# Attention output tiles moved between PSUM pools with a longer delay before the final transposes, small modulation DMAs moved to the GpSimd queue, and the first background plan shortened

A Trainium2 kernel in Tile, reviewed for correctness before it was run.

## The reference

~~~python
import math
import jax, jax.numpy as jnp
from jax import lax
import numpy as np
D_MODEL = 1024
BATCH = 1
SEQ = 256
DEPTH = 2
N_MIXERS = 2
N_HEADS = 8
HEAD_DIM = D_MODEL // N_HEADS
DIFF_HALF = HEAD_DIM // 2
MOBA_BLOCK = 256
MOBA_TOPK = 3
Q_BLOCK = 128
D_FF = -(-8 * D_MODEL // (3 * 256)) * 256
N_BUCKETS = 32
MAX_EXACT = N_BUCKETS // 2
MAX_DISTANCE = 2048
N_MOBA_LAYERS = (DEPTH + 1) // 2
N_DIFF_LAYERS = DEPTH // 2
RMS_EPS = 1e-6
NEG_INF = -1e30
def rms_norm(x, g):
    x32 = x.astype(jnp.float32)
    y = x32 * lax.rsqrt(jnp.mean(x32 * x32, axis=-1, keepdims=True) + RMS_EPS)
    return (y * g.astype(jnp.float32)).astype(x.dtype)
def t5_bucket(rel):
    n = jnp.maximum(rel, 0)
    nf = jnp.maximum(n, 1).astype(jnp.float32)
    large = MAX_EXACT + (jnp.log(nf / MAX_EXACT) / math.log(MAX_DISTANCE / MAX_EXACT)
                         * (N_BUCKETS - MAX_EXACT)).astype(jnp.int32)
    large = jnp.minimum(large, N_BUCKETS - 1)
    return jnp.where(n < MAX_EXACT, n, large)
def moba_attention(h, w_qkv, w_o, rel_table):
    B, S, _ = h.shape
    pad = (-S) % MOBA_BLOCK
    s_pad = S + pad
    nb = s_pad // MOBA_BLOCK
    nq = s_pad // Q_BLOCK
    k_sel_n = min(MOBA_TOPK, nb)
    q, k, v = jnp.split(h @ w_qkv, 3, axis=-1)
    def heads(t):
        t = t.reshape(B, S, N_HEADS, HEAD_DIM).transpose(0, 2, 1, 3)
        return jnp.pad(t, ((0, 0), (0, 0), (0, pad), (0, 0)))
    q = heads(q) * (HEAD_DIM ** -0.5)
    k, v = heads(k), heads(v)
    k_blk = k.reshape(B, N_HEADS, nb, MOBA_BLOCK, HEAD_DIM)
    v_blk = v.reshape(B, N_HEADS, nb, MOBA_BLOCK, HEAD_DIM)
    k_mean = jnp.mean(k_blk, axis=3)
    q_blocks = q.reshape(B, N_HEADS, nq, Q_BLOCK, HEAD_DIM).transpose(2, 0, 1, 3, 4)
    b_idx = jnp.arange(B)[:, None, None, None]
    h_idx = jnp.arange(N_HEADS)[None, :, None, None]
    table_t = rel_table.T
    def one_block(args):
        qb, qi = args
        q_pos = qi * Q_BLOCK + jnp.arange(Q_BLOCK)
        own = qi // (MOBA_BLOCK // Q_BLOCK)
        gate = jnp.einsum('bhqd,bhnd->bhqn', qb, k_mean).astype(jnp.float32)
        gate = jnp.where(jnp.arange(nb) < own, gate, NEG_INF)
        _, sel = lax.top_k(gate, k_sel_n)
        slot_valid = jnp.repeat(jnp.arange(k_sel_n) < own, MOBA_BLOCK)
        k_sel = k_blk[b_idx, h_idx, sel].reshape(B, N_HEADS, Q_BLOCK, k_sel_n * MOBA_BLOCK, HEAD_DIM)
        v_sel = v_blk[b_idx, h_idx, sel].reshape(B, N_HEADS, Q_BLOCK, k_sel_n * MOBA_BLOCK, HEAD_DIM)
        k_pos_sel = (sel[..., None] * MOBA_BLOCK + jnp.arange(MOBA_BLOCK)).reshape(
            B, N_HEADS, Q_BLOCK, k_sel_n * MOBA_BLOCK)
        bias_sel = table_t[h_idx, t5_bucket(q_pos[None, None, :, None] - k_pos_sel)]
        s_sel = jnp.einsum('bhqd,bhqkd->bhqk', qb, k_sel).astype(jnp.float32) + bias_sel.astype(jnp.float32)
        s_sel = jnp.where(slot_valid, s_sel, NEG_INF)
        k_own = lax.dynamic_slice_in_dim(k, own * MOBA_BLOCK, MOBA_BLOCK, axis=2)
        v_own = lax.dynamic_slice_in_dim(v, own * MOBA_BLOCK, MOBA_BLOCK, axis=2)
        k_pos_own = own * MOBA_BLOCK + jnp.arange(MOBA_BLOCK)
        rel_own = q_pos[:, None] - k_pos_own[None, :]
        bias_own = jnp.moveaxis(rel_table[t5_bucket(rel_own)], -1, 0)
        s_own = jnp.einsum('bhqd,bhkd->bhqk', qb, k_own).astype(jnp.float32) + bias_own[None].astype(jnp.float32)
        s_own = jnp.where(rel_own >= 0, s_own, NEG_INF)
        p = jax.nn.softmax(jnp.concatenate([s_sel, s_own], axis=-1), axis=-1).astype(v.dtype)
        n_sel = k_sel_n * MOBA_BLOCK
        return (jnp.einsum('bhqk,bhqkd->bhqd', p[..., :n_sel], v_sel)
                + jnp.einsum('bhqk,bhkd->bhqd', p[..., n_sel:], v_own))
    o = lax.map(one_block, (q_blocks, jnp.arange(nq)))
    o = o.transpose(1, 0, 3, 2, 4).reshape(B, s_pad, D_MODEL)[:, :S]
    return o @ w_o
def diff_attention(h, w_qkv, w_o, lam, subln_g, rel_table, layer_idx):
    B, S, _ = h.shape
    nq = S // Q_BLOCK
    lambda_init = 0.8 - 0.6 * math.exp(-0.3 * layer_idx)
    q, k, v = jnp.split(h @ w_qkv, 3, axis=-1)
    q = q.reshape(B, S, N_HEADS, 2, DIFF_HALF).transpose(0, 2, 3, 1, 4) * (DIFF_HALF ** -0.5)
    k = k.reshape(B, S, N_HEADS, 2, DIFF_HALF).transpose(0, 2, 3, 1, 4)
    v = v.reshape(B, S, N_HEADS, HEAD_DIM).transpose(0, 2, 1, 3)
    lam32 = lam.astype(jnp.float32)
    lam_full = (jnp.exp(jnp.sum(lam32[0] * lam32[1])) - jnp.exp(jnp.sum(lam32[2] * lam32[3]))
                + lambda_init)
    q_blocks = q.reshape(B, N_HEADS, 2, nq, Q_BLOCK, DIFF_HALF).transpose(3, 0, 1, 2, 4, 5)
    k_pos = jnp.arange(S)
    def one_block(args):
        qb, qi = args
        q_pos = qi * Q_BLOCK + jnp.arange(Q_BLOCK)
        rel = q_pos[:, None] - k_pos[None, :]
        bias = jnp.moveaxis(rel_table[t5_bucket(rel)], -1, 0)
        s = jnp.einsum('bhcqd,bhckd->bhcqk', qb, k).astype(jnp.float32) + bias[None, :, None].astype(jnp.float32)
        s = jnp.where(rel >= 0, s, NEG_INF)
        p = jax.nn.softmax(s, axis=-1)
        a = p[:, :, 0] - lam_full * p[:, :, 1]
        return jnp.einsum('bhqk,bhkd->bhqd', a.astype(v.dtype), v)
    o = lax.map(one_block, (q_blocks, jnp.arange(nq)))
    o = o.transpose(1, 2, 0, 3, 4).reshape(B, N_HEADS, S, HEAD_DIM)
    o = rms_norm(o, subln_g) * (1.0 - lambda_init)
    o = o.transpose(0, 2, 1, 3).reshape(B, S, D_MODEL)
    return o @ w_o
def swiglu(h, w_in, w_out):
    g, u = jnp.split(h @ w_in, 2, axis=-1)
    return (jax.nn.silu(g) * u) @ w_out
def first_inputs(seed: int = 0) -> dict:
    key = jax.random.key(seed)
    ks = jax.random.split(key, 16)
    f32 = jnp.float32
    D = D_MODEL
    return {
        "x": jax.random.normal(ks[0], (BATCH, SEQ, D), f32),
        "c": jax.random.normal(ks[1], (BATCH, D), f32),
        "rel_bias": 0.5 * jax.random.normal(ks[2], (N_BUCKETS, N_HEADS), f32),
        "ada_w": jax.random.normal(ks[3], (DEPTH, D, 6 * D), f32) * D ** -0.5,
        "ada_b": 0.01 * jax.random.normal(ks[4], (DEPTH, 6 * D), f32),
        "norm_g": 1.0 + 0.1 * jax.random.normal(ks[5], (DEPTH, 4, D), f32),
        "moba_w_qkv": jax.random.normal(ks[6], (N_MOBA_LAYERS, D, 3 * D), f32) * D ** -0.5,
        "moba_w_o": jax.random.normal(ks[7], (N_MOBA_LAYERS, D, D), f32) * D ** -0.5,
        "diff_w_qkv": jax.random.normal(ks[8], (N_DIFF_LAYERS, D, 3 * D), f32) * D ** -0.5,
        "diff_w_o": jax.random.normal(ks[9], (N_DIFF_LAYERS, D, D), f32) * D ** -0.5,
        "diff_lambda": 0.1 * jax.random.normal(ks[10], (N_DIFF_LAYERS, 4, DIFF_HALF), f32),
        "diff_subln_g": 1.0 + 0.1 * jax.random.normal(ks[11], (N_DIFF_LAYERS, HEAD_DIM), f32),
        "ffn_w_in": jax.random.normal(ks[12], (DEPTH, D, 2 * D_FF), f32) * D ** -0.5,
        "ffn_w_out": jax.random.normal(ks[13], (DEPTH, D_FF, D), f32) * D_FF ** -0.5,
    }
def first_block(x, c, rel_bias, ada_w, ada_b, norm_g, moba_w_qkv, moba_w_o, diff_w_qkv, diff_w_o,
              diff_lambda, diff_subln_g, ffn_w_in, ffn_w_out):
    c_act = jax.nn.silu(c)
    for i in range(DEPTH):
        mod = (c_act @ ada_w[i] + ada_b[i])[:, None, :]
        sh_a, sc_a, g_a, sh_f, sc_f, g_f = jnp.split(mod, 6, axis=-1)
        h = rms_norm(x, norm_g[i, 0]) * (1.0 + sc_a) + sh_a
        if i % N_MIXERS == 0:
            y = moba_attention(h, moba_w_qkv[i // 2], moba_w_o[i // 2], rel_bias)
        else:
            y = diff_attention(h, diff_w_qkv[i // 2], diff_w_o[i // 2], diff_lambda[i // 2],
                               diff_subln_g[i // 2], rel_bias, i)
        x = x + g_a * rms_norm(y, norm_g[i, 1])
        h = rms_norm(x, norm_g[i, 2]) * (1.0 + sc_f) + sh_f
        x = x + g_f * rms_norm(swiglu(h, ffn_w_in[i], ffn_w_out[i]), norm_g[i, 3])
    return x
DEPTH_2 = 1
N_MIXERS_2 = 3
CONF_CONV_WIDTH = 31
POOL_WINDOWS = (2, 4, 8, 16)
POOL_GROUPS = len(POOL_WINDOWS)
POOL_GROUP_DIM = D_MODEL // POOL_GROUPS
SHORT_CONV_WIDTH = 3
FFN_CONV_WIDTH = 3
D_FF_2 = 2816
LN_EPS = 1e-5
N_A = (DEPTH_2 + N_MIXERS_2 - 1) // N_MIXERS_2
N_B = (DEPTH_2 + N_MIXERS_2 - 2) // N_MIXERS_2
N_C = (DEPTH_2 + N_MIXERS_2 - 3) // N_MIXERS_2
def rmsnorm(x, g):
    x32 = x.astype(jnp.float32)
    y = x32 * lax.rsqrt(jnp.mean(x32 * x32, axis=-1, keepdims=True) + RMS_EPS)
    return y.astype(x.dtype) * g
def layernorm(x, g, b):
    x32 = x.astype(jnp.float32)
    mu = jnp.mean(x32, axis=-1, keepdims=True)
    var = jnp.mean(jnp.square(x32 - mu), axis=-1, keepdims=True)
    y = (x32 - mu) * lax.rsqrt(var + LN_EPS)
    return y.astype(x.dtype) * g + b
def causal_dwconv(x, w):
    k, ch = w.shape
    return lax.conv_general_dilated(
        x, w[:, None, :].astype(x.dtype), window_strides=(1,), padding=[(k - 1, 0)],
        dimension_numbers=("NWC", "WIO", "NWC"), feature_group_count=ch)
def conformer_conv_module(h, w1, b1, dw_w, dw_b, ln_g, ln_b, w2, b2):
    u = h @ w1 + b1
    a, gt = jnp.split(u, 2, axis=-1)
    u = a * jax.nn.sigmoid(gt)
    u = causal_dwconv(u, dw_w) + dw_b
    u = jax.nn.silu(layernorm(u, ln_g, ln_b))
    return u @ w2 + b2
def pooling_mixer(h, group_w, group_b, ch_scale):
    bsz, t_len, d = h.shape
    h32 = h.astype(jnp.float32)
    cs = jnp.cumsum(h32, axis=1)
    pos = jnp.arange(1, t_len + 1, dtype=jnp.float32)[None, :, None]
    means = []
    for g, w in enumerate(POOL_WINDOWS):
        csg = cs[..., g * POOL_GROUP_DIM:(g + 1) * POOL_GROUP_DIM]
        prev = jnp.pad(csg, ((0, 0), (w, 0), (0, 0)))[:, :t_len]
        means.append((csg - prev) / jnp.minimum(pos, float(w)))
    pooled = (jnp.concatenate(means, axis=-1) - h32).astype(h.dtype)
    pooled = pooled.reshape(bsz, t_len, POOL_GROUPS, POOL_GROUP_DIM)
    mixed = jnp.einsum("btgc,gcd->btgd", pooled, group_w).reshape(bsz, t_len, d)
    return (mixed + group_b) * ch_scale
def short_conv_mixer(h, w_in, w_conv, w_out):
    bcx = h @ w_in
    gb, gc, v = jnp.split(bcx, 3, axis=-1)
    return (gb * causal_dwconv(gc * v, w_conv)) @ w_out
def conv_ffn(h, w_up, dw_w, dw_b, w_down):
    u = causal_dwconv(h @ w_up, dw_w) + dw_b
    gt, v = jnp.split(u, 2, axis=-1)
    return (jax.nn.silu(gt) * v) @ w_down
def second_inputs(seed: int = 0) -> dict:
    key = jax.random.key(seed)
    ks = iter(jax.random.split(key, 40))
    d, f = D_MODEL, D_FF_2
    def nrm(shape, scale):
        return scale * jax.random.normal(next(ks), shape, jnp.float32)
    def gain(shape):
        return 1.0 + nrm(shape, 0.05)
    return {
        "x": nrm((BATCH, SEQ, d), 1.0),
        "c": nrm((BATCH, d), 1.0),
        "mod_w": nrm((DEPTH_2, d, 6 * d), 0.5 * d ** -0.5),
        "mod_b": nrm((DEPTH_2, 6 * d), 0.02),
        "norm_pre_mix": gain((DEPTH_2, d)),
        "norm_post_mix": gain((DEPTH_2, d)),
        "norm_pre_ffn": gain((DEPTH_2, d)),
        "norm_post_ffn": gain((DEPTH_2, d)),
        "a_pw1_w": nrm((N_A, d, 2 * d), d ** -0.5),
        "a_pw1_b": nrm((N_A, 2 * d), 0.02),
        "a_dw_w": nrm((N_A, CONF_CONV_WIDTH, d), CONF_CONV_WIDTH ** -0.5),
        "a_dw_b": nrm((N_A, d), 0.02),
        "a_ln_g": gain((N_A, d)),
        "a_ln_b": nrm((N_A, d), 0.02),
        "a_pw2_w": nrm((N_A, d, d), d ** -0.5),
        "a_pw2_b": nrm((N_A, d), 0.02),
        "b_group_w": nrm((N_B, POOL_GROUPS, POOL_GROUP_DIM, POOL_GROUP_DIM), POOL_GROUP_DIM ** -0.5),
        "b_group_b": nrm((N_B, d), 0.02),
        "b_scale": gain((N_B, d)),
        "c_in_w": nrm((N_C, d, 3 * d), d ** -0.5),
        "c_conv_w": nrm((N_C, SHORT_CONV_WIDTH, d), SHORT_CONV_WIDTH ** -0.5),
        "c_out_w": nrm((N_C, d, d), d ** -0.5),
        "f_up_w": nrm((DEPTH_2, d, 2 * f), d ** -0.5),
        "f_dw_w": nrm((DEPTH_2, FFN_CONV_WIDTH, 2 * f), FFN_CONV_WIDTH ** -0.5),
        "f_dw_b": nrm((DEPTH_2, 2 * f), 0.02),
        "f_down_w": nrm((DEPTH_2, f, d), f ** -0.5),
    }
def second_block(x, c, mod_w, mod_b, norm_pre_mix, norm_post_mix, norm_pre_ffn, norm_post_ffn,
              a_pw1_w, a_pw1_b, a_dw_w, a_dw_b, a_ln_g, a_ln_b, a_pw2_w, a_pw2_b,
              b_group_w, b_group_b, b_scale,
              c_in_w, c_conv_w, c_out_w,
              f_up_w, f_dw_w, f_dw_b, f_down_w):
    c_act = jax.nn.silu(c)
    for i in range(DEPTH_2):
        mod = c_act @ mod_w[i] + mod_b[i]
        sh_m, sc_m, gt_m, sh_f, sc_f, gt_f = [m[:, None, :] for m in jnp.split(mod, 6, axis=-1)]
        h = rmsnorm(x, norm_pre_mix[i]) * (1.0 + sc_m) + sh_m
        kind, slot = i % N_MIXERS_2, i // N_MIXERS_2
        if kind == 0:
            y = conformer_conv_module(h, a_pw1_w[slot], a_pw1_b[slot], a_dw_w[slot], a_dw_b[slot],
                                      a_ln_g[slot], a_ln_b[slot], a_pw2_w[slot], a_pw2_b[slot])
        elif kind == 1:
            y = pooling_mixer(h, b_group_w[slot], b_group_b[slot], b_scale[slot])
        else:
            y = short_conv_mixer(h, c_in_w[slot], c_conv_w[slot], c_out_w[slot])
        x = x + gt_m * rmsnorm(y, norm_post_mix[i])
        h = rmsnorm(x, norm_pre_ffn[i]) * (1.0 + sc_f) + sh_f
        y = conv_ffn(h, f_up_w[i], f_dw_w[i], f_dw_b[i], f_down_w[i])
        x = x + gt_f * rmsnorm(y, norm_post_ffn[i])
    return x
def setup_inputs(seed=0):
    out = dict(first_inputs(seed))
    for name, value in second_inputs(seed + 1).items():
        if name != "x":
            out[name + "_2"] = value
    return out
def reference(
    x, c, rel_bias, ada_w, ada_b, norm_g, moba_w_qkv, moba_w_o, diff_w_qkv, diff_w_o,
    diff_lambda, diff_subln_g, ffn_w_in, ffn_w_out, c_2, mod_w_2, mod_b_2, norm_pre_mix_2,
    norm_post_mix_2, norm_pre_ffn_2, norm_post_ffn_2, a_pw1_w_2, a_pw1_b_2, a_dw_w_2, a_dw_b_2,
    a_ln_g_2, a_ln_b_2, a_pw2_w_2, a_pw2_b_2, b_group_w_2, b_group_b_2, b_scale_2, c_in_w_2,
    c_conv_w_2, c_out_w_2, f_up_w_2, f_dw_w_2, f_dw_b_2, f_down_w_2,
):
    x = first_block(
        x, c, rel_bias, ada_w, ada_b, norm_g, moba_w_qkv, moba_w_o, diff_w_qkv, diff_w_o,
        diff_lambda, diff_subln_g, ffn_w_in, ffn_w_out,
    )
    return second_block(
        x, c_2, mod_w_2, mod_b_2, norm_pre_mix_2, norm_post_mix_2, norm_pre_ffn_2,
        norm_post_ffn_2, a_pw1_w_2, a_pw1_b_2, a_dw_w_2, a_dw_b_2, a_ln_g_2, a_ln_b_2,
        a_pw2_w_2, a_pw2_b_2, b_group_w_2, b_group_b_2, b_scale_2, c_in_w_2, c_conv_w_2,
        c_out_w_2, f_up_w_2, f_dw_w_2, f_dw_b_2, f_down_w_2,
    )
_drawn_inputs = setup_inputs
def setup_inputs(seed=0):
    import zlib
    import numpy as np
    out = dict(_drawn_inputs(seed))
    spreads = {}
    factors = {'mod_b_2': 2.814,
     'norm_pre_mix_2': 5.671,
     'norm_post_mix_2': 6.04,
     'norm_pre_ffn_2': 4.676,
     'norm_post_ffn_2': 6.213,
     'a_pw1_b_2': 8.0,
     'a_dw_b_2': 7.641,
     'a_ln_g_2': 5.156,
     'a_ln_b_2': 8.0,
     'a_pw2_b_2': 8.0,
     'f_dw_b_2': 8.0}
    for name, (base, spread) in spreads.items():
        noise = np.random.default_rng([zlib.crc32(name.encode()), seed]).standard_normal(out[name].shape)
        drawn = base * np.exp(spread * noise) if base else spread * noise
        out[name] = __import__('jax').numpy.asarray(drawn.astype(out[name].dtype))
    for name, factor in factors.items():
        out[name] = (out[name] * factor).astype(out[name].dtype)
    return out
~~~

## The kernel before

This version passed the check below.

Parts that the change does not touch are left out, as marked.

~~~python
import math
from contextlib import ExitStack, nullcontext
import numpy as np
import concourse.bass as bass
import concourse.tile as tile
from concourse import mybir
from concourse.masks import make_identity
from concourse._compat import with_exitstack
F32 = mybir.dt.float32
F32R = mybir.dt.float32r
AF = mybir.ActivationFunctionType
ALU = mybir.AluOpType
PSUM = bass.MemoryType.PSUM
DRAM = bass.MemoryType.DRAM
P = 128
S = 256
D = 1024
NH = 8
DH = 128
FF = 2816
NK = D // P
EPS = 1e-6
LN_EPS = 1e-5
CW = 31
N_BUCKETS = 32
MAX_DISTANCE = 2048
BIG = 1e30
DVE_TILES = 2
PE_TILES = tuple(range(DVE_TILES, D // P))
UW = S + CW
TURN = (10, 11)
# ... lines 32 to 41 left out
def net(ctx: ExitStack, tc: tile.TileContext, a, out):
    nc = tc.nc
    def pool(name, bufs, **kw):
        return ctx.enter_context(tc.tile_pool(name=name, bufs=bufs, **kw))
# ... lines 46 to 52 left out
    big = pool("big", 1)
    acc = pool("acc", 4, space=PSUM)
    up = pool("up", 2, space=PSUM)
    tr = pool("tr", 2, space=PSUM)
    dram = pool("dram", 1, space=DRAM)
    newest = {}
    spare = ["v", "oh", "ol"]
    def load(parts):
        if spare:
            raw = big.tile([P, 2048], F32, name="raw0", tag=spare.pop())
        else:
            raw = rawp.tile([P, 2048], F32, name="raw")
        for dst, src in parts(raw):
            nc.sync.dma_start(dst, src)
        return raw
    def parked(*tags):
        rooms = []
        for tag in tags:
            if tag == "q":
                for _ in range(2):
                    t = two.tile([P, 1024], F32R, name="park", tag=tag)
                    rooms.append(t)
            else:
                t = big.tile([P, 2, 1024], F32R, name="park", tag=tag)
                rooms += [t[:, 0, :], t[:, 1, :]]
        return rooms
    def split(raw, blocks=False, rooms=None, after=None):
        pieces = []
        for j in range(2):
# ... lines 82 to 84 left out
            else:
                h = hlp.tile([P, 1024], F32R, name="h")
                l = hlp.tile([P, 1024], F32R, name="l")
# ... lines 88 to 109 left out
                    for i, c in enumerate(cols)]
        return parts
    def half_split(raw, rooms=None):
        return [tuple(t.rearrange("p (k n) -> p k n", k=2) for t in hl) for hl in split(raw, rooms=rooms)]
    def half_unit(w, q, cols, rooms=None):
        return half_split(load(half_parts(w, q, cols)), rooms=rooms)
    later = []
    def mm3(ps, lh, ll, rh, rl, start, stop):
        nc.tensor.matmul(ps, lh, rh, start=start, stop=False, skip_group_check=True)
        nc.tensor.matmul(ps, lh, rl, start=False, stop=False, skip_group_check=True)
        last = nc.tensor.matmul(ps, ll, rh, start=False, stop=stop, skip_group_check=True).ins
        for job in later:
            job[0] -= 1
        while later and later[0][0] <= 0:
            with tc.issue_after(last):
                later.pop(0)[1]()
    def flush():
        while later:
            later.pop(0)[1]()
    ident = one.tile([P, P], F32, name="ident")
    make_identity(nc, ident)
    ones32 = one.tile([P, 32], F32, name="ones32")
    nc.vector.memset(ones32, 1.0)
    mhalf = one.tile([P, 2], F32, name="mhalf")
    nc.gpsimd.memset(mhalf, -0.5)
    x = one.tile([P, 2, D], F32, name="x")
    def silu_vec(src, name, queue):
        c = one.tile([P, 8], F32, name=name + "_v")
        queue.dma_start(c, src.rearrange("(p k) -> p k", p=P))
        cs = one.tile([P, 8], F32, name=name + "_s")
        return cs, lambda: nc.scalar.activation(cs, c, AF.Silu)
    c1, make = silu_vec(a["c"][0], "c1", nc.sync)
    make()
    c2, make_c2 = silu_vec(a["c_2"][0], "c2", nc.gpsimd)
    def halves(t):
        return [t[:, 0:512], t[:, 512:1024]]
    def bcast(vec):
        return bass.AP(tensor=vec.tensor, offset=vec.offset, ap=[[0, P], [1, D]])
    def bcast_coef(vec):
        t = coef.tile([P, D], F32, name="coef")
        nc.sync.dma_start(t, bcast(vec))
        return t
    scratch = dram.tile([18, D], F32, name="scratch")
    bquad = one.tile([P, 256], F32, name="bquad")
    gquad = one.tile([P, 256], F32, name="gquad")
    for t in (bquad, gquad):
        nc.gpsimd.memset(t, 0.0)
    def load_quad(vec, t, queue=nc.sync):
        queue.dma_start(t.rearrange("(g r) n -> g r n", r=32)[:, 0, :], vec.rearrange("(g n) -> g n", g=4))
        return t
    def mod_load(w, j, r):
        src = w[:, j * D:j * D + D].rearrange("(p k) n -> p k n", k=8)[:, 2 * r:2 * r + 2, :]
        return load(lambda raw: [(raw.rearrange("p (k n) -> p k n", k=2), src)])
    def mod_sum(w, j, c):
        t = None
        for r in range(4):
            raw = mod_load(w, j, r)
            for kk in range(2):
                k = 2 * r + kk
                src = raw[:, 1024 * kk:1024 * kk + 1024]
                if k == 0:
                    t = one.tile([P, D], F32, name="gemv")
                with tc.issue_after(newest["split"]):
                    if k == 0:
                        nc.vector.tensor_scalar(t, src, c[:, 0:1], None, op0=ALU.mult)
                    else:
                        nc.vector.scalar_tensor_tensor(t, src, c[:, k:k + 1], t, op0=ALU.mult, op1=ALU.add)
            yield t if r == 3 else None
    def mod_finish(row, j, g, slot):
        if g is not None:
            gq = load_quad(g, gquad)
            if j % 3 == 1:
                nc.vector.scalar_tensor_tensor(row, row, 1.0, gq, op0=ALU.add, op1=ALU.mult)
            else:
                nc.vector.tensor_mul(row, row, gq)
        nc.sync.dma_start(scratch[slot].rearrange("(g n) -> g n", g=4),
                          row.rearrange("(g r) n -> g r n", r=32)[:, 0, :])
    def mod_vector(w, b, j, g, slot, c):
        bq = load_quad(b[j * D:j * D + D], bquad)
        for t in mod_sum(w, j, c):
            if t is None:
                yield
        ps = tr.tile([P, 512], F32, name="tr")
        for q in range(4):
            nc.tensor.matmul(ps[32 * q:32 * q + 32, 0:256], ones32, t[:, 256 * q:256 * q + 256],
                             start=True, stop=True, tile_position=(0, 32 * q), skip_group_check=True)
        row = work.tile([P, 256], F32, name="row", tag="w")
        nc.vector.tensor_add(row, ps[:, 0:256], bq)
        mod_finish(row, j, g, slot)
        done.add(slot)
        yield
    jobs = []
    for layer in range(3):
        if layer < 2:
            w, b, c = a["ada_w"][layer], a["ada_b"][layer], c1
            gains = [a["norm_g"][layer, i] for i in range(4)]
        else:
            w, b, c = a["mod_w_2"][0], a["mod_b_2"][0], c2
            gains = [a[n][0] for n in ("norm_pre_mix_2", "norm_post_mix_2", "norm_pre_ffn_2", "norm_post_ffn_2")]
        g_of = {0: None, 1: gains[0], 2: gains[1], 3: None, 4: gains[2], 5: gains[3]}
        for j in (1, 0, 2, 4, 3, 5):
            jobs.append((w, b, j, g_of[j], layer * 6 + j, c))
    done = set()
    def background():
        for job in jobs[2:]:
            w, b, j, g, slot, c = job
            yield from mod_vector(w, b, j, g, slot, c)
    bg = background()
    plan = {"left": 0, "slots": 0, "skip": 0}
    def bg_plan(steps, slots, skip=0):
        plan.update(left=steps, slots=slots, skip=skip)
    def bg_step():
        if plan["skip"]:
            plan["skip"] -= 1
            return
        if plan["slots"] <= 0:
            return
        n = -(-plan["left"] // plan["slots"])
        plan["slots"] -= 1
        plan["left"] -= n
        for _ in range(n):
            next(bg, None)
    def fetch(layer, j):
        slot = layer * 6 + j
        while slot not in done:
            next(bg)
        return bcast_coef(scratch[slot])
    def first_columns():
        rows = work.tile([24, P], F32, name="rowsm", tag="w")
# ... lines 239 to 241 left out
        ps = tr.tile([P, 512], F32, name="tr")
        nc.tensor.transpose(ps[:, 0:24], rows, ident[:24, :24])
        col = one.tile([P, 3, 8], F32, name="mcol")
# ... lines 245 to 247 left out
    def first_rows():
        for h in range(2):
            nc.sync.dma_start(x[:, h, :], a["x"][0, h * P:h * P + P, :])
        for h in range(2):
            ss = small.tile([P, 2], F32, name="ss")
# ... lines 253 to 256 left out
            for n in range(2):
                t = two.tile([P, 512], F32, name="hn")
                nc.vector.tensor_scalar(t, src[n], r, None, op0=ALU.mult)
                ps = tr.tile([P, 512], F32, name="tr")
# ... lines 261 to 265 left out
    def first_load(t):
        w = jobs[0][0]
        tiles = []
        for i in range(4):
            m = rawp.tile([P, 2, 2, 512], F32, name="raw")
            for n, j in enumerate((1, 0)):
                nc.sync.dma_start(m[:, :, n], w[:, j * D + 512 * t:j * D + 512 * t + 512].rearrange(
                    "(p r) n -> p r n", r=8)[:, 2 * i:2 * i + 2, :])
            tiles.append(m)
        return tiles
    def first_tiles(T, t, rows, col):
        c = jobs[0][5]
        g = one.tile([P, 2, 2, 256], F32, name="fgem", tag="gemv")
        if t == 0:
            ps = tr.tile([P, 512], F32, name="tr")
# ... lines 281 to 287 left out
            ps = tr.tile([P, 512], F32, name="tr")
# ... lines 289 to 291 left out
        else:
# ... lines 293 to 298 left out
            ps = tr.tile([P, 512], F32, name="tr")
# ... lines 300 to 304 left out
        m = small.tile([P, 2, 4], F32, name="fcols")
# ... lines 306 to 309 left out
        for b in range(4):
            k = k0 + b
            v = work.tile([P, S], F32, name="fv", tag="w")
# ... lines 313 to 315 left out
    def first_project(w):
        T = new_T("t")
        col = first_columns()
        turned = first_rows()
        vals = [[acc.tile([P, 512], F32, name="acc") for _ in range(2)] for _ in range(2)]
        qk = [up.tile([P, 512], F32, name="up") for _ in range(2)]
# ... lines 322 to 361 left out
    nb = big.tile([P, NH, S], F32, name="nb")
    def bias_tiles():
        st = hlp.tile([P, 1024], F32, name="stage", tag="h")
        hot, tab, u, flip = st[0:N_BUCKETS, 0:384], st[0:N_BUCKETS, 384:392], st[0:NH, 400:784], st[:, 800:928]
        nc.gpsimd.dma_start(tab, a["rel_bias"])
        nc.gpsimd.dma_start(hot, a["hot"])
        nc.gpsimd.dma_start(flip, a["flip"])
        ps = tr.tile([P, 512], F32, name="tr")
        nc.tensor.matmul(ps[:NH, 0:384], tab, hot, start=True, stop=True)
        nc.vector.tensor_scalar(u, ps[:NH, 0:384], -1.0, None, op0=ALU.mult)
        nc.vector.memset(u[:, 256:384], BIG)
        d = dram.tile([NH, 384], F32, name="biasrows")
        nc.gpsimd.dma_start(d, u)
        tps = []
        for i in range(2):
            tp = hlp.tile([P, 1024], F32, name="toep", tag="l")
            nc.gpsimd.dma_start(tp.rearrange("p (h n) -> p h n", h=4),
                                bass.AP(tensor=d.tensor, offset=d.offset + 4 * 384 * i,
                                        ap=[[1, P], [384, 4], [1, S]]))
            tps.append(tp)
        yield
        for i, tp in enumerate(tps):
            for j in range(2):
                ps = tr.tile([P, 512], F32, name="tr")
                nc.tensor.matmul(ps, flip, tp[:, 512 * j:512 * j + 512], start=True, stop=True)
                nc.scalar.activation(nb[:, 4 * i + 2 * j:4 * i + 2 * j + 2, :].rearrange("p h n -> p (h n)"), ps,
                                     AF.Copy)
        yield
    lam_init = 0.8 - 0.6 * math.exp(-0.3 * 1)
    nlam = one.tile([P, 1], F32, name="nlam")
    def lam_col():
        v = a["diff_lambda"][0]
        t = work.tile([P, 4, 64], F32, name="lamv", tag="w")
        nc.gpsimd.dma_start(t, bass.AP(tensor=v.tensor, offset=v.offset, ap=[[0, P], [64, 4], [1, 64]]))
        e = small.tile([P, 2], F32, name="lame")
        j = work.tile([P, 64], F32, name="lamj", tag="w")
# ... lines 398 to 400 left out
        ex = small.tile([P, 2], F32, name="lamx")
        nc.scalar.activation(ex, e, AF.Exp)
        df = small.tile([P, 1], F32, name="lamd")
        nc.vector.tensor_sub(df, ex[:, 1:2], ex[:, 0:1])
        nc.vector.tensor_scalar(nlam, df, -lam_init, None, op0=ALU.add)
    vcol = one.tile([P, 41], F32, name="vcol")
    fcol = one.tile([P, 4, 44], F32, name="fcol")
    dcol = one.tile([P, DVE_TILES, CW], F32, name="dcol")
    def columns():
        r1 = two.tile([41, P], F32, name="rowsa", tag="kk")
        at = 0
        for v, n in ((a["a_pw1_b_2"][0], 16), (a["a_dw_b_2"][0], 8), (a["a_ln_g_2"][0], 8),
                     (a["a_ln_b_2"][0], 8), (a["diff_subln_g"][0], 1)):
            nc.sync.dma_start(r1[at:at + n, :], v.rearrange("(k p) -> k p", p=P))
            at += n
        ps = tr.tile([P, 512], F32, name="tr")
# ... lines 417 to 419 left out
        for i in range(4):
            rf = two.tile([44, P], F32, name="rowsf", tag="kk")
            v = a["f_dw_b_2"][0] if i == 3 else a["f_dw_w_2"][0, i]
            nc.sync.dma_start(rf, v.rearrange("(k p) -> k p", p=P))
            ps = tr.tile([P, 512], F32, name="tr")
            nc.tensor.transpose(ps[:, :44], rf, ident[:44, :44])
            nc.vector.tensor_copy(fcol[:, i, :], ps[:, :44])
        rd = two.tile([CW, DVE_TILES * P], F32, name="rowsd", tag="kk")
        nc.sync.dma_start(rd, a["a_dw_w_2"][0, :, 0:DVE_TILES * P])
        ps = tr.tile([P, 512], F32, name="tr")
        for t in range(DVE_TILES):
            nc.tensor.transpose(ps[:, t * CW:t * CW + CW], rd[:, t * P:t * P + P], ident[:CW, :CW])
        nc.vector.tensor_copy(dcol.rearrange("p t k -> p (t k)"), ps[:, :DVE_TILES * CW])
    sel = one.tile([P, 32], F32, name="sel")
    taps = one.tile([P, 8, 32], F32, name="taps")
    conv_lhs = {}
    def conv_taps():
# ... lines 437 to 440 left out
        for i in range(2):
            r = work.tile([P, 4, 32], F32, name="tapr", tag="w")
            if i == 1:
                nc.vector.memset(r[96:128, 3, :], 0.0)
            for q in range(4):
                m = 4 * i + q
                n = min(4, CW - 4 * m)
                nc.sync.dma_start(r[32 * q:32 * q + 32, 0:n, :],
                                  bass.AP(tensor=w.tensor, offset=w.offset + 4 * m * D, ap=[[32, 32], [D, n], [1, 32]]))
            ps = tr.tile([P, 512], F32, name="tr")
            nc.tensor.transpose(ps[:, 0:P], r.rearrange("p j c -> p (j c)"), ident)
            nc.vector.tensor_copy(taps[:, 4 * i:4 * i + 4, :].rearrange("p m t -> p (m t)"), ps[:, 0:P])
    def conv_weights(ts):
        for t in ts:
            i = PE_TILES.index(t)
            if i < 4:
                if i % 2 == 0:
                    base = big.tile([P, 2, 8, 4, 32], F32, name="dwl", tag=("oh", "ol")[i // 2])
                d = base[:, i % 2]
            elif i == 4:
                d = one.tile([P, 8, 4, 32], F32, name="dwl4", tag="gemv")
            else:
                d = coef.tile([P, 8, 4, 32], F32, name="dwl5", tag="coef")
# ... lines 464 to 468 left out
    def squares(ss, i, src):
        junk = one.tile([P, 512], mybir.dt.bfloat16, name="junk")
        nc.scalar.activation(junk, src, AF.Square, scale=1.0 / 32, accum_out=ss[:, i:i + 1])
    def rstd_of(ss):
        v = small.tile([P, 1], F32, name="var")
        nc.gpsimd.tensor_scalar(v, ss[:, 0:1], ss[:, 1:2], EPS, op0=ALU.add, op1=ALU.add)
        r = small.tile([P, 1], F32, name="rstd")
        nc.gpsimd.tensor_tensor(r, v, mhalf[:, 0:1], op=ALU.pow)
        return r
    def scaled(src, by, tag="hn"):
        ss = small.tile([P, 2], F32, name="ss")
        ts = []
        for n in range(2):
            squares(ss, n, src[n])
            t = two.tile([P, 512], F32, name="hn", tag=tag)
# ... lines 484 to 492 left out
    def new_T(name):
        th = big.tile([P, NK, S], F32R, name=name + "h")
        tl = big.tile([P, NK, S], F32R, name=name + "l")
        return th, tl
    def norm_T(h, scale, shift, T):
# ... lines 498 to 500 left out
        def turn(n, t):
            ps = tr.tile([P, 512], F32, name="tr")
# ... lines 503 to 520 left out
    def project(T, w, c0, tags=(), between=None, early=0):
        ps = [[acc.tile([P, 512], F32, name="acc") for _ in range(2)] for _ in range(2)]
        units = []
        for u in range(4):
# ... lines 525 to 531 left out
            if between and u < 3:
                between(u)
        yield 0, ps[0]
        for n in range(2):
            for u in range(early, 4):
                rows_matmul(ps[1], T, units[u], 2 * u, 1, NK, (n,))
        yield 1, ps[1]
    def cols_matmul(ps, T, unit, between=None):
        for b, (wh, wl) in enumerate(unit):
# ... lines 541 to 544 left out
    def lead(T, w, cols, count):
        units, tiles = [], []
        def half(j, h):
            ps = up.tile([P, 512], F32, name="up")
# ... lines 549 to 554 left out
        for j in range(count):
            units.append([pc for q in range(2) for pc in half_unit(
                w, q, [c + 256 * j for c in cols], parked("v", "nb") if j == q == 0 else None)])
            t = two.tile([P, 2, 512], F32, name="led", tag="q")
            tiles.append(t)
            half(j, 0)
        for j in range(count):
            half(j, 1)
            for b in range(2):
                ps = tr.tile([P, 512], F32, name="tr")
                for i in range(2):
                    for h in range(2):
                        c0 = 256 * i + 128 * b
                        nc.tensor.transpose(ps[:, 256 * i + 128 * h:256 * i + 128 * h + 128],
                                            tiles[j][:, h, c0:c0 + 128], ident)
                yield ps.rearrange("p (b n) -> p b n", b=2)
    def col_blocks(T, w, cols, n, count=2):
        yield from lead(T, w, cols, count)
        for j in range(count, n // 2):
            units = [cols_unit(w, c + 256 * j) for c in cols]
            for b in range(2):
                ps = up.tile([P, 512], F32, name="up")
                pv = ps.rearrange("p (b n) -> p b n", b=2)
                cols_matmul(pv, T, [u[b] for u in units])
                yield pv
    def block(diff, i, blk, q, kk, v, T):
        n = blk + 1
        nk = P * n
        qs = slice(blk * P, blk * P + P)
        nc2 = 2 if diff else 1
        ps = [up.tile([P, 512], F32, name="up") for _ in range(nc2)]
        mn = small.tile([P, nc2, 2], F32, name="mn")
        sm = small.tile([P, nc2, 2], F32, name="sm")
        for b in range(2):
            for c in range(nc2):
                rows = slice(64 * c, 64 * c + 64) if diff else slice(0, P)
                nc.tensor.matmul(ps[c][:, 256 * b:256 * b + nk], q[rows, b, qs], kk[rows, b, 0:nk], start=True,
                                 stop=True, skip_group_check=True)
        e = {}
        for b in range(2):
            for c in range(nc2):
                s = e[b, c] = work.tile([P, nk], F32, name="sc", tag="w")
                nc.vector.tensor_tensor_reduce(out=s, in0=ps[c][:, 256 * b:256 * b + nk],
                                               in1=nb[:, 2 * i + b, S - nk:], scale=1.0, scalar=3.0e38,
                                               op0=ALU.add, op1=ALU.min, accum_out=mn[:, c, b:b + 1])
                nc.scalar.activation(s, s, AF.Exp, bias=mn[:, c, b:b + 1], scale=-1.0, accum_out=sm[:, c, b:b + 1])
        r = small.tile([P, nc2, 2], F32, name="rs")
        nc.vector.reciprocal(r, sm)
        if diff:
            rl = small.tile([P, 2], F32, name="rl")
            nc.vector.scalar_tensor_tensor(rl, r[:, 1, :], nlam, sm[:, 0, :], op0=ALU.mult, op1=ALU.mult)
        for b in range(2):
            if diff:
                nc.vector.scalar_tensor_tensor(e[b, 0], e[b, 1], rl[:, b:b + 1], e[b, 0], op0=ALU.mult, op1=ALU.add)
            else:
                nc.vector.tensor_scalar(e[b, 0], e[b, 0], r[:, 0, b:b + 1], None, op0=ALU.mult)
        if i < 3:
            yield
        yield
        pt = tr.tile([P, 512], F32, name="tr")
        for b in range(2):
            for k in range(n):
                nc.tensor.transpose(pt[:, (n * b + k) * P:(n * b + k) * P + P], e[b, 0][:, k * P:k * P + P], ident)
        et = two.tile([P, 2, n, P], F32, name="et", tag="hn")
        nc.scalar.activation(et.rearrange("p b k n -> p (b k n)"), pt[:, 0:2 * nk], AF.Copy)
        yield
        po = tr.tile([P, 512], F32, name="tr")
        for b in range(2):
            vs = slice((2 * i + b) * DH, (2 * i + b) * DH + DH)
            for k in range(n):
                lr = (v[:, k, vs], et[:, b, k, :])
                nc.tensor.matmul(po[:, b * P:b * P + P], *(lr[::-1] if diff else lr), start=k == 0, stop=k == blk,
                                 skip_group_check=True)
        pv, pn = (po[:, j:j + 256].rearrange("p (b n) -> p b n", b=2) for j in (0, 256))
        dst = [t[:, 2 * i:2 * i + 2, qs] for t in T]
        if not diff:
            nc.scalar.activation(dst[0], pv, AF.Copy)
            nc.vector.tensor_sub(dst[1], pv, dst[0].bitcast(F32))
            return
        ss = small.tile([P, 2], F32, name="oss")
        junk = one.tile([P, 512], mybir.dt.bfloat16, name="junk")
        for b in range(2):
            nc.scalar.activation(junk[:, 0:128], pv[:, b, :], AF.Square, scale=r[:, 0, b:b + 1],
                                 accum_out=ss[:, b:b + 1])
        var = small.tile([P, 2], F32, name="ovar")
        nc.gpsimd.tensor_scalar(var, ss, 1.0 / DH, EPS, op0=ALU.mult, op1=ALU.add)
        rn = small.tile([P, 2], F32, name="orstd")
        nc.gpsimd.tensor_tensor(rn, var, mhalf, op=ALU.pow)
        o = work.tile([P, 2, P], F32, name="on", tag="w")
        for b in range(2):
            nc.vector.tensor_scalar(o[:, b, :], pv[:, b, :], r[:, 0, b:b + 1], rn[:, b:b + 1], op0=ALU.mult,
                                    op1=ALU.mult)
        yield
        for b in range(2):
            nc.tensor.transpose(pn[:, b, :], o[:, b, :], ident)
        nc.scalar.activation(dst[0], pn, AF.Identity, scale=subg)
        nc.vector.scalar_tensor_tensor(dst[1], pn, subg, dst[0].bitcast(F32), op0=ALU.mult, op1=ALU.subtract)
    def attention(diff, T, w_qkv, w_o, first):
        v = big.tile([P, 2, D], F32, name="v")
        pairs = []
        scale = -float(DH // (2 if diff else 1)) ** -0.5
        def pair(pq, pk):
            q = two.tile([P, 2, S], F32, name="q")
            nc.scalar.activation(q, pq.rearrange("p (b n) -> p b n", b=2), AF.Copy, scale=scale)
            yield
            kk = two.tile([P, 2, S], F32, name="kk")
            nc.scalar.activation(kk, pk.rearrange("p (b n) -> p b n", b=2), AF.Copy)
            pairs.append((q, kk))
        if first:
            T, qk, vals = first_project(w_qkv)
            for h, ps in enumerate(vals):
                for n in range(2):
                    nc.scalar.activation(v[:, h, 512 * n:512 * n + 512], ps[n], AF.Copy)
            for _ in pair(*qk):
                pass
            next(bias)
            lam_col()
        else:
            for h, ps in project(T, w_qkv, 2 * D, ("oh", "ol")):
                for n in range(2):
                    nc.scalar.activation(v[:, h, 512 * n:512 * n + 512], ps[n], AF.Copy)
        O = new_T("o")
        flight, waiting = [], []
        def step(new):
            if new and waiting:
                flight.append(waiting.pop(0))
            for g in flight[::-1]:
                if next(g, flight) is flight:
                    flight.remove(g)
        turns = [0]
        def slot():
            turns[0] += 1
            step(turns[0] % 2)
        def heads(i):
            q, kk = pairs[i]
            for blk in range(2):
                waiting.append(block(diff, i, blk, q, kk, v, O))
        if first:
            heads(0)
        for i in range(len(pairs), 4):
            pq = acc.tile([P, 512], F32, name="acc")
            cols_matmul(pq.rearrange("p (b n) -> p b n", b=2), T, cols_unit(w_qkv, 256 * i), slot)
            bg_step()
            pk = acc.tile([P, 512], F32, name="acc")
            made = pair(pq, pk)
            next(made)
            cols_matmul(pk.rearrange("p (b n) -> p b n", b=2), T, cols_unit(w_qkv, D + 256 * i), slot)
            bg_step()
            next(made, None)
            heads(i)
        step(True)
        def between(u):
            step(True)
            while u == 3 and (waiting or flight):
                step(True)
        yield from project(O, w_o, 0, (), between, 1)
    def swiglu(T, w_in, w_out, hooks):
        NCH = FF // 256
        LAG = 2
        ups, ms, hid, downs = {}, {}, {}, {}
        banks = [[acc.tile([P, 512], F32, name="acc") for _ in range(2)] for _ in range(2)]
# ... lines 716 to 718 left out
        def up_half(j, h):
            ps = up.tile([P, 512], F32, name="up")
# ... lines 721 to 726 left out
        def gated(ps):
            g = work.tile([P, 256], F32, name="sg", tag="w")
            nc.scalar.activation(g, ps[:, 0:256], AF.Silu)
            m = work.tile([P, 256], F32, name="m", tag="w")
            nc.vector.tensor_mul(m, g, ps[:, 256:512])
            return m
        def parts(v, shape, room=None):
            mh, ml = room or [work.tile(shape, F32R, name=n, tag="w") for n in ("mh", "ml")]
# ... lines 735 to 737 left out
        def turn(j, h):
            m = ms.pop((j, h))
            ps = tr.tile([P, 512], F32, name="tr")
# ... lines 741 to 745 left out
        def up_cols(j):
            units = [cols_unit(w_in, c + 256 * j) for c in (0, FF)]
            kept = two.tile([P, 2, 2, S], F32R, name="kept", tag="q") if j >= NCH - 2 else None
            for b in range(2):
                ps = up.tile([P, 512], F32, name="up")
# ... lines 751 to 768 left out
        for d in range(NCH):
# ... lines 770 to 781 left out
            bg_step()
        yield 0, banks[0]
        for n in range(2):
            for d in late:
                down_half(d, 1, (n,))
        yield 1, banks[1]
    def conformer(T, w1, w2, b2):
        lw = conv_lhs
        ud = dram.tile([D, UW], F32, name="ud")
        us = {}
        z = None
        for t, pv in enumerate(col_blocks(T, w1, [0, D], NK)):
            if t == 0:
                z = big.tile([P, NK, S], F32, name="z", tag="nb")
            if t == 4:
                conv_weights(PE_TILES[4:])
            sg = work.tile([P, S], F32, name="sg", tag="w")
            nc.scalar.activation(sg, pv[:, 1, :], AF.Sigmoid, bias=b_pw1[:, 8 + t:9 + t])
            if t in PE_TILES:
                u = two.tile([P, UW], F32, name="up", tag="kk")
            else:
                if not us:
                    ub = big.tile([P, DVE_TILES, UW], F32, name="ud", tag="v")
                u = us[t] = ub[:, t, :]
            nc.gpsimd.memset(u[:, 0:CW - 1], 0.0)
            nc.gpsimd.memset(u[:, S + CW - 1:], 0.0)
            nc.vector.scalar_tensor_tensor(u[:, CW - 1:S + CW - 1], pv[:, 0, :], b_pw1[:, t:t + 1], sg,
                                           op0=ALU.add, op1=ALU.mult)
            if t in PE_TILES:
                nc.sync.dma_start(ud[t * P:t * P + P, :], u)
        def conv_dve(ts):
            for t in ts:
# ... lines 814 to 820 left out
        def conv_pe(t, h):
            ur = hlp.tile([P, 4, P + 28], F32, name="ur", tag="hl"[t % 2])
            for j in range(4):
                src = ud[t * P:t * P + P, h * P + j:]
                nc.sync.dma_start(ur[32 * j:32 * j + 32], bass.AP(tensor=ud.tensor, offset=src.offset,
                                                                ap=[[UW, 32], [32 * UW, 4], [1, P + 28]]))
            ps = acc.tile([P, 512], F32, name="acc")
# ... lines 828 to 833 left out
        G = new_T("t")
        def ln_stats(h):
            hs = slice(h * P, h * P + P)
            pss = []
            st = small.tile([P, 2, 6], F32, name="bst")
            for n in range(2):
                ps = tr.tile([P, 512], F32, name="tr")
# ... lines 841 to 845 left out
            mv = small.tile([P, 2], F32, name="bmv")
            nc.vector.bn_aggr(mv, st)
            var = small.tile([P, 1], F32, name="var")
            nc.gpsimd.tensor_scalar(var, mv[:, 1:2], LN_EPS, None, op0=ALU.add)
            r = small.tile([P, 1], F32, name="rstd")
            nc.gpsimd.tensor_tensor(r, var, mhalf[:, 0:1], op=ALU.pow)
            ts = []
            for n in range(2):
                t = two.tile([P, 512], F32, name="hn")
# ... lines 855 to 857 left out
        def ln_apply(h, ts):
            hs = slice(h * P, h * P + P)
            for n, t in enumerate(ts):
                ps = up.tile([P, 512], F32, name="up")
                sv = two.tile([P, 4, P], F32, name="sv", tag="kk")
# ... lines 863 to 886 left out
        bb = two.tile([P, D], F32, name="bb", tag="q")
        nc.sync.dma_start(bb, bcast(b2))
        for h, ps in project(G, w2, 0, (), between):
            ys = []
            for n in range(2):
                y = two.tile([P, 512], F32, name="y", tag="kk")
                nc.vector.tensor_add(y, ps[n], bb[:, 512 * n:512 * n + 512])
                ys.append(y)
            yield h, ys
    def conv_ffn(T, w_up, w_down):
        NT = FF // P
        banks = [[acc.tile([P, 512], F32, name="acc") for _ in range(2)] for _ in range(2)]
        hid, downs = {}, {}
        blocks = col_blocks(T, w_up, [0, FF], NT)
        def up_tile(t):
            pv = next(blocks)
            zz = two.tile([P, 2, S], F32, name="zz", tag="q")
# ... lines 904 to 909 left out
                    nc.vector.scalar_tensor_tensor(zz[:, b, lag:], pv[:, b, 0:S - lag], fcol[:, i, f:f + 1],
                                                   zz[:, b, lag:], op0=ALU.mult, op1=ALU.add)
            g = work.tile([P, 256], F32, name="sg", tag="w")
            nc.scalar.activation(g, zz[:, 0, :], AF.Silu)
            m = work.tile([P, 256], F32, name="m", tag="w")
            nc.vector.tensor_mul(m, g, zz[:, 1, :])
            mh = work.tile([P, S], F32R, name="mh", tag="w")
            ml = work.tile([P, S], F32R, name="ml", tag="w")
            nc.scalar.activation(mh, m, AF.Copy)
            nc.vector.tensor_sub(ml, m, mh.bitcast(F32))
            hid[t] = (mh, ml)
        def down_half(t, h, ns=(0, 1)):
            mh, ml = (m[:, h * P:h * P + P] for m in hid[t])
            wh, wl = downs[t // 2][t % 2]
            for n in ns:
                sl = slice(512 * n, 512 * n + 512)
                mm3(banks[h][n], mh, ml, wh[:, sl], wl[:, sl], t == 0, t == NT - 1)
        late = []
        LAG = 2
        for t in range(NT + LAG):
            if t < NT:
                up_tile(t)
                bg_step()
            d = t - LAG
            if d >= 0:
                if d % 2 == 0:
                    downs[d // 2] = rows_unit(w_down, d, 0)
                down_half(d, 0)
                if d < NT - 4:
                    down_half(d, 1)
                else:
                    late.append(d)
        yield 0, banks[0]
        for n in range(2):
            for d in late:
                down_half(d, 1, (n,))
        yield 1, banks[1]
    T = None
    bias = bias_tiles()
    hooks = ({4: columns, 6: conv_taps}, {5: lambda: conv_weights(PE_TILES[0:2]), 7: lambda: conv_weights(PE_TILES[2:4])})
    stages = []
    for layer in range(2):
        w_qkv, w_o = ((a["moba_w_qkv"][0], a["moba_w_o"][0]), (a["diff_w_qkv"][0], a["diff_w_o"][0]))[layer]
        stages.append((layer, 2, lambda T, l=layer, q=w_qkv, o=w_o: attention(l == 1, T, q, o, l == 0)))
        stages.append((layer, 5, lambda T, l=layer: swiglu(T, a["ffn_w_in"][l], a["ffn_w_out"][l], hooks[l])))
    stages.append((2, 2, lambda T: conformer(T, a["a_pw1_w_2"][0], a["a_pw2_w_2"][0], a["a_pw2_b_2"][0])))
    stages.append((2, 5, lambda T: conv_ffn(T, a["f_up_w_2"][0], a["f_down_w_2"][0])))
    plans = ((12, 10, 0), (16, 17), (12, 12), (20, 17), (0, 0), (4, 4, 4))
    for i, (layer, gate, run) in enumerate(stages):
        bg_plan(*plans[i])
        for h, ys in run(T):
            if h == 0:
                g = fetch(layer, gate)
                if i + 1 < len(stages):
                    l2, j2 = (layer, 3) if gate == 2 else (layer + 1, 0)
                    scale, shift = halves(fetch(l2, j2 + 1)), halves(fetch(l2, j2))
                    T = new_T("o" if i == 4 else "t")
            residual(h, ys, g)
            if i + 1 < len(stages):
                norm_T(h, scale, shift, T)
            else:
                for n in range(2):
                    sl = slice(512 * n, 512 * n + 512)
                    nc.sync.dma_start(out[0, h * P:h * P + P, sl], x[:, h, sl])
_INS = ["x", "c", "rel_bias", "ada_w", "ada_b", "norm_g", "moba_w_qkv", "moba_w_o", "diff_w_qkv", "diff_w_o",
        "diff_lambda", "diff_subln_g", "ffn_w_in", "ffn_w_out", "c_2", "mod_w_2", "mod_b_2", "norm_pre_mix_2",
        "norm_post_mix_2", "norm_pre_ffn_2", "norm_post_ffn_2", "a_pw1_w_2", "a_pw1_b_2", "a_dw_w_2", "a_dw_b_2",
        "a_ln_g_2", "a_ln_b_2", "a_pw2_w_2", "a_pw2_b_2", "f_up_w_2", "f_dw_w_2", "f_dw_b_2", "f_down_w_2"]
def kernel(**inputs):
    import concourse.bacc as _bacc
    from concourse.bass_utils import run_bass_kernel_spmd as _run
    nc = _bacc.Bacc("TRN2", target_bir_lowering=False, num_devices=1)
    arrays, aps = {}, {}
    host = {n: np.ascontiguousarray(inputs[n]) for n in _INS}
    host["hot"] = bucket_rows()
    host["flip"] = np.ascontiguousarray(np.eye(P, dtype=np.float32)[::-1])
    for n, v in host.items():
        arrays[f"in_{n}_dram"] = v
        aps[n] = nc.dram_tensor(f"in_{n}_dram", v.shape, mybir.dt.from_np(v.dtype), kind="ExternalInput").ap()
    out = nc.dram_tensor("out_0_dram", (1, S, D), F32, kind="ExternalOutput").ap()
    with tile.TileContext(nc) as tc:
        net(tc, aps, out)
    r = _run(nc, [arrays], core_ids=[0])
    return r.results[0]["out_0_dram"]
~~~

## The change

The change relieves the two-bank `tr` pool during attention. The probability-times-value product of the first five blocks now goes to the four-bank `acc` pool, which has room while the query and key projections run. In differential attention those blocks also wait one more step before their final transposes, so the norm chain is hidden behind projection matmuls. The small bias, gain and scratch-row transfers leave the sync queue, which streams weights, for the GpSimd queue. The first stage's background modulation work is packed into seven slots instead of ten.

~~~diff
--- before.py
+++ after.py
@@ -153,9 +153,9 @@
     bquad = one.tile([P, 256], F32, name="bquad")
     gquad = one.tile([P, 256], F32, name="gquad")
     for t in (bquad, gquad):
         nc.gpsimd.memset(t, 0.0)
-    def load_quad(vec, t, queue=nc.sync):
+    def load_quad(vec, t, queue=nc.gpsimd):
         queue.dma_start(t.rearrange("(g r) n -> g r n", r=32)[:, 0, :], vec.rearrange("(g n) -> g n", g=4))
         return t
     def mod_load(w, j, r):
         src = w[:, j * D:j * D + D].rearrange("(p k) n -> p k n", k=8)[:, 2 * r:2 * r + 2, :]
@@ -181,9 +181,9 @@
             if j % 3 == 1:
                 nc.vector.scalar_tensor_tensor(row, row, 1.0, gq, op0=ALU.add, op1=ALU.mult)
             else:
                 nc.vector.tensor_mul(row, row, gq)
-        nc.sync.dma_start(scratch[slot].rearrange("(g n) -> g n", g=4),
+        nc.gpsimd.dma_start(scratch[slot].rearrange("(g n) -> g n", g=4),
                           row.rearrange("(g r) n -> g r n", r=32)[:, 0, :])
     def mod_vector(w, b, j, g, slot, c):
         bq = load_quad(b[j * D:j * D + D], bquad)
         for t in mod_sum(w, j, c):
@@ -617,9 +617,10 @@
                 nc.tensor.transpose(pt[:, (n * b + k) * P:(n * b + k) * P + P], e[b, 0][:, k * P:k * P + P], ident)
         et = two.tile([P, 2, n, P], F32, name="et", tag="hn")
         nc.scalar.activation(et.rearrange("p b k n -> p (b k n)"), pt[:, 0:2 * nk], AF.Copy)
         yield
-        po = tr.tile([P, 512], F32, name="tr")
+        roomy = 2 * i + blk < 5
+        po = acc.tile([P, 512], F32, name="acc") if roomy else tr.tile([P, 512], F32, name="tr")
         for b in range(2):
             vs = slice((2 * i + b) * DH, (2 * i + b) * DH + DH)
             for k in range(n):
                 lr = (v[:, k, vs], et[:, b, k, :])
@@ -643,8 +644,10 @@
         o = work.tile([P, 2, P], F32, name="on", tag="w")
         for b in range(2):
             nc.vector.tensor_scalar(o[:, b, :], pv[:, b, :], r[:, 0, b:b + 1], rn[:, b:b + 1], op0=ALU.mult,
                                     op1=ALU.mult)
+        if roomy:
+            yield
         yield
         for b in range(2):
             nc.tensor.transpose(pn[:, b, :], o[:, b, :], ident)
         nc.scalar.activation(dst[0], pn, AF.Identity, scale=subg)
@@ -953,9 +956,9 @@
         stages.append((layer, 2, lambda T, l=layer, q=w_qkv, o=w_o: attention(l == 1, T, q, o, l == 0)))
         stages.append((layer, 5, lambda T, l=layer: swiglu(T, a["ffn_w_in"][l], a["ffn_w_out"][l], hooks[l])))
     stages.append((2, 2, lambda T: conformer(T, a["a_pw1_w_2"][0], a["a_pw2_w_2"][0], a["a_pw2_b_2"][0])))
     stages.append((2, 5, lambda T: conv_ffn(T, a["f_up_w_2"][0], a["f_down_w_2"][0])))
-    plans = ((12, 10, 0), (16, 17), (12, 12), (20, 17), (0, 0), (4, 4, 4))
+    plans = ((12, 7, 0), (16, 17), (12, 12), (20, 17), (0, 0), (4, 4, 4))
     for i, (layer, gate, run) in enumerate(stages):
         bg_plan(*plans[i])
         for h, ys in run(T):
             if h == 0:
~~~

## The check

The check is the build for the chip, then a run in the instruction-level simulator with its race detector on. The run must end, and the outputs must be finite and agree with the reference within bounds. The ways it can end:

A. it passes
B. a data race: two accesses to the same memory (SBUF, PSUM or DRAM) that nothing orders, a PSUM bank conflict among them
C. a semaphore race: a wait that different increments can meet, or an increment or clear that is not ordered with a wait and can change what the wait sees
D. deadlock or hang: instructions wait on each other for ever, whether the build finds the cycle, the simulator stops, or the run times out
E. NaN or inf turns up in an output or on the way
F. wrong values: finite, but they differ from the reference by more than the check allows
G. a read of memory that was never written or still holds another tile's data, or an access out of bounds
H. the build refuses the kernel: no space, an operand or instruction that the hardware rules do not allow, or a check of the builder such as low-precision accumulation
I. the chip stops the program with an error

## The review, before the run

**`acc` slots: the main risk.** PSUM is full: `acc` 4 + `up` 2 + `tr` 2 banks. The new `po` is named `"acc"`, like `pq`, so it shares the four slots and adds no bank.

The schedule depends on how often `cols_matmul` calls `slot`. Its inner lines are hidden. One call per 128-column block, two per `cols_matmul`, fits the two blocks that each pair adds. Every odd turn starts a block, and `flight[::-1]` steps the newest first.

*First attention (not diff).* There are 12 turns. Block Bk starts at turn 2k+1 and writes `po` at turn 2k+4, where it also evacuates it and ends. B4 ends at turn 12, before `project(O, ...)`. B5 would write `po` after unit 0. `2 * i + blk < 5` excludes exactly B5 and later.

*Diff attention.* There are 16 turns. Bk starts at turn 2k+5, writes `po` at 2k+8 and turns it at 2k+10 because of the extra yield. First writes run `pk1, po0, pq2, po1, pk2, po2, pq3, po3, pk3, po4, ps x4`. Inside the loop at most two `po` tiles and one projection tile are open, which is three of four.

**Least trusted place: B4 in diff attention.** Its `po` is written at turn 16. Its idle step falls in the lone `step(True)`, and its transposes come in `between(0)`, after unit 0. `po4` and the four `ps` tiles make five for four slots.

The last `ps` tile must therefore wait for `po4`. Releasing `po4` needs only `nc.tensor.transpose(pn[:, b, :], o[:, b, :], ident)` and the two writes to `dst`. Those need `o`, `subg` and `ident`, allocate nothing, and read no projection result. Here Tile keeps first-write order only within a tag, so these ready transposes need not wait for the blocked matmul. This costs at most a stall and closes no cycle.

**O before its readers.** Unit u reads heads 2u and 2u+1. Unit 0 needs B0 and B1, finished at turns 10 and 12. Unit 1 needs B2, finished at turn 14. Unit 2 needs B4, finished in `between(0)`, before unit 2. B5 to B7 keep their old step counts, so no read of `O` precedes its write in code.

**Work slots (`tag="w"`).** `o` lives one step longer. At a new block's scores the count is four new `e`, two older `e` and one `o`: seven, which the old code already reached. Releasing `o` needs no new slot.

**`et` and `tr`.** `et` still ends at the `po` matmuls, and their `acc` slot comes free as above. `tr` now has fewer claimants.

**PSUM bits and numerics.** The two `po` groups run one after the other in one bank. `pn` overwrites the other half after that, as before. Only the bank changes, not the arithmetic.

**GpSimd DMAs.** `bquad` and `gquad` are zeroed by `nc.gpsimd.memset` and then filled by DMA from the same engine. Tile counts engine, sequencer and DMA lanes separately, so it can order the memset, the DMA and the DVE read. The next `load_quad` waits for the DVE reader through the same tracking.

`scratch[slot]` is written from GpSimd and read by `bcast_coef` on sync. It is a pool DRAM tile, and the hand-built read keeps `vec.tensor` and `vec.offset`. The Trainium skill's DMA page says that even one queue does not order dependent DMAs, so the old sync-to-sync pair already relied on this tracking.

The transfers are four fp32 runs of 1 KiB with no cast, transpose or PSUM operand, which the software path takes.

**Background plan.** `(12, 7, 0)` issues 2, 2, 2, 2, 2, 1, 1. Three vectors of four steps make 12, enough for slots 2, 4 and 3. If fewer calls occur, `while slot not in done: next(bg)` finishes them. The order of `gemv`, `row` and `tr` uses within one vector is unchanged.

**Chances.** A 0.88, B 0.02, C 0.01, D 0.05, E 0.005, F 0.01, G 0.01, H 0.01, I 0.005.

Forecast: A

## The result

The version passed the check.

## An earlier try

An earlier version of this change deadlocked:

~~~text
DeadlockException: Deadlock detected!
Tile dwl4_7413 (needed by I-7414, InstTensorTensor from kernel.py::465) is waiting for a slot of tag 'gemv' of pool 'one' (bufs=1); all of that tag's slots are held by gemv_6751.
Tile coef_8366 (needed by I-8367, InstDMACopy from kernel.py::150) is waiting for a slot of tag 'coef' (without tag= or offset=, a tile's tag is its name) of pool 'coef' (bufs=3); all of that tag's slots are held by coef_8362, coef_8364, dwl5_7422.
Tile h_8288 (needed by I-8290, InstActivation from kernel.py::92) is waiting for a slot of tag 'h' (without tag= or offset=, a tile's tag is its name) of pool 'hlp' (bufs=8); all of that tag's slots are held by h_8217, h_8222, h_8264, h_8269, ur_7850, ur_7951, ur_8029, ur_8131.
Tile park_8501 (needed by I-8508, InstActivation from kernel.py::92) is waiting for a slot of tag 'nb' of pool 'big' (bufs=1); all of that tag's slots are held by z_7273.
Tile raw_8551 (needed by I-8552, InstDMACopy from kernel.py::66) is waiting for a slot of tag 'raw' (without tag= or offset=, a tile's tag is its name) of pool 'rawp' (bufs=4); all of that tag's slots are held by raw_8286, raw_8334, raw_8502, raw_8511.
[cut]
~~~

From that version to this one:

~~~diff
--- before.py
+++ after.py
@@ -951,19 +951,19 @@
     bias = bias_tiles()
     hooks = ({4: columns, 6: conv_taps}, {5: lambda: conv_weights(PE_TILES[0:2]), 7: lambda: conv_weights(PE_TILES[2:4])})
     stages = []
     for layer in range(2):
         w_qkv, w_o = ((a["moba_w_qkv"][0], a["moba_w_o"][0]), (a["diff_w_qkv"][0], a["diff_w_o"][0]))[layer]
         stages.append((layer, 2, lambda T, l=layer, q=w_qkv, o=w_o: attention(l == 1, T, q, o, l == 0)))
         stages.append((layer, 5, lambda T, l=layer: swiglu(T, a["ffn_w_in"][l], a["ffn_w_out"][l], hooks[l])))
     stages.append((2, 2, lambda T: conformer(T, a["a_pw1_w_2"][0], a["a_pw2_w_2"][0], a["a_pw2_b_2"][0])))
     stages.append((2, 5, lambda T: conv_ffn(T, a["f_up_w_2"][0], a["f_down_w_2"][0])))
-    plans = ((15, 8, 0), (16, 17), (12, 12), (20, 17), (0, 0), (4, 4, 4))
+    plans = ((12, 7, 0), (16, 17), (12, 12), (20, 17), (0, 0), (4, 4, 4))
     for i, (layer, gate, run) in enumerate(stages):
         bg_plan(*plans[i])
         for h, ys in run(T):
             if h == 0:
                 g = fetch(layer, gate)
                 if i + 1 < len(stages):
                     l2, j2 = (layer, 3) if gate == 2 else (layer + 1, 0)
                     scale, shift = halves(fetch(l2, j2 + 1)), halves(fetch(l2, j2))
                     T = new_T("o" if i == 4 else "t")
~~~

## Which parts matter

Each of these was run through the same check:

- the change without its part at lines 157 to 157 (from `def load_quad(vec, t, queue=nc.sync):`) of the kernel before: passed the check
- the change without its part at lines 185 to 185 (from `nc.sync.dma_start(scratch[slot].rearrange("(g n) -> g n", g=4),`) of the kernel before: passed the check

## Why

**Background plan: decided by the earlier try.** The deadlocked version differs from this one only in the first plan: `(15, 8, 0)` there, `(12, 7, 0)` here.

One modulation vector takes four `next(bg)` calls, three yields in the loop over `mod_sum` and one at the end. Its `gemv` tile, in a pool with one buffer, stays open from the first call to the fourth. The same slot is claimed by `d = one.tile([P, 8, 4, 32], F32, name="dwl4", tag="gemv")` in the conformer, whose plan is `(0, 0)`.

Here the first four plans add up to 12 + 16 + 12 + 20 = 60, fifteen whole vectors, if the calls, some of them in lines left out, issue each plan in full. The last plan finishes the sixteenth, so no `gemv` is open when `dwl4` is written. `fetch` also stops only at the end of a vector, so stage 0 ends at 12 in both the old and the new plan.

With 15 the sum is 63, and the sixteenth vector has been started but not finished. In code order `gemv_6751` is first written before the conformer. `dwl4_7413` follows in the conformer at `t == 4`. The vector's remaining steps come only in `conv_ffn`, after four skipped calls.

So `dwl4` waits for `gemv_6751`. That tile is released only after the remaining weight loads, which come later in tag `raw`. The tool shows `raw_8551` waiting for raw slots, `h_8288` waiting for slots held partly by four `ur` tiles, and `park_8501` waiting for `z_7273`. The `ur` tiles and `z` belong to the convolution, which needs `dwl4`. That closes the cycle, as far as the cut report shows.

The tile numbers agree. `coef_8362`, `coef_8364` and `coef_8366` are two apart, which leaves no room for background steps between the conformer's three `fetch` calls. Fifteen vectors were therefore already complete, and the open one was the sixteenth. The six shown `bg_step` calls of stage 0 would have issued only 12 steps under `(15, 8, 0)`, so lines left out must contain further calls. Whether 14 or 15 steps ran is not settled; either leaves a vector open.

**`acc` slots.** `po` shares four slots with `pq`, `pk` and the four output tiles of `project`. `roomy = 2 * i + blk < 5` limits it to B0 to B4. Assuming two `slot` calls per `cols_matmul`, B4 writes `po` at the last turn of the loop, before any output tile. Its work after that turn in differential attention allocates nothing and reads no output tile.

A bound of 6 would admit B5, whose `po` would be written in `between(0)`. Had unit 0 by then opened all four output tiles, `po` would wait for any one of them, while two of them, those of the second row half, wait for B5's part of `O`; whether that closes a cycle is not settled. Not run. Nor is the extra yield tested without the pool change, or the reverse.

**Queue changes.** `bquad` and `gquad` are zeroed by `nc.gpsimd.memset`, filled by DMA and read by VectorE; `scratch` is written by DMA and read by `bcast_coef`. All are pool tiles, so Tile orders each pair whichever queue issues it. The two runs with one queue change left out passed, as did the whole, so three combinations of issuing queues hold. No run shows that either move was needed.

## On a chip

The pass does not show whether the change saves time. By the Trainium skill's SBUF page, descriptors for DMAs issued from GpSimd are delayed while VectorE holds the shared port pair, so the moved `load_quad` and `scratch` transfers may arrive later on a chip; no chip run is shown.

## The review in hindsight

The forecast was right. The `acc` count, with B5 and later excluded by `2 * i + blk < 5` and B4's late steps allocating nothing, is sound as far as the shown lines go.

There is one real gap, in the argument about the background plan. The review wrote "Three vectors of four steps make 12, enough for slots 2, 4 and 3" and rested safety on `while slot not in done: next(bg)`, which guards only against too few steps. It did not ask what happens to a vector left half done by too many.

It added "The order of `gemv`, `row` and `tr` uses within one vector is unchanged", and named no user of `gemv` outside the vector. The line `name="dwl4", tag="gemv"` and the conformer's `(0, 0)` plan were both printed. Noting that stage 0 ends at 12 steps, a whole number of vectors, under both the old plan that passed and the new one would have closed the point about `dwl4`. The review named B4 in `acc` as the least trusted place, while the one deadlock on record came from the plan.

## What to carry to other kernels

When background work is cut into steps, check that the steps taken before each phase end on a whole unit if that phase reuses the unit's single-buffer tag. Add up the steps issued over all phases, counting the calls as well as the budgets, since a surplus in the first can stay open until a tag is reclaimed much later. Search for every `tag=` that names the slot, not only the function that usually owns it.
